# A change to a kernel

A Trainium2 kernel in Tile. Each change is traced through the code before it is run; then its result is given, and at the end why.

## The inputs

From the reference program:

~~~python
D_MODEL = 1024
BATCH = 1
SEQ = 512
DEPTH = 1
HEAD_DIM = 64
ROPE_THETA = 500000.0
NORM_EPS = 1e-6
Q_BLOCK = 128
MLA_HEADS = 8
MLA_Q_RANK = 256
MLA_KV_RANK = 128
MLA_NOPE_DIM = 64
MLA_ROPE_DIM = 32
MLA_V_DIM = 64
MLA_WIDTH = MLA_HEADS * MLA_V_DIM
NSA_HEADS = 8
NSA_KV_GROUPS = 2
NSA_HPG = NSA_HEADS // NSA_KV_GROUPS
NSA_ROPE_DIM = HEAD_DIM // 4
NSA_WIDTH = NSA_HEADS * HEAD_DIM
NSA_KV_WIDTH = NSA_KV_GROUPS * HEAD_DIM
CMP_BLOCK = 32
CMP_STRIDE = 16
CMP_HIDDEN = 2 * HEAD_DIM
SLC_BLOCK = 64
SLC_TOPK = 16
WINDOW = 512
FORCE_SCORE = 1e9
MIX_WIDTH = MLA_WIDTH + NSA_WIDTH
D_FF = 4 * D_MODEL
IN_SIZES = (MLA_Q_RANK, MLA_KV_RANK, MLA_ROPE_DIM, NSA_WIDTH, 6 * NSA_KV_WIDTH, 3 * NSA_HEADS)
IN_COLS = MLA_Q_RANK + MLA_KV_RANK + MLA_ROPE_DIM + NSA_WIDTH + 6 * NSA_KV_WIDTH + 3 * NSA_HEADS
kernel_name = 'hymba_mla_nsa_hybrid_layer'
_drawn_inputs = setup_inputs
def setup_inputs(seed: int = 0) -> dict:
    key = jax.random.key(seed)
    keys = jax.random.split(key, 32)
    f32 = jnp.float32
    L = DEPTH
    flat = CMP_BLOCK * HEAD_DIM
    def w(i, shape, fan_in):
        return jax.random.normal(keys[i], shape, f32) * fan_in ** -0.5
    def gain(i, shape):
        return 1.0 + 0.02 * jax.random.normal(keys[i], shape, f32)
    def small(i, shape, s=0.01):
        return s * jax.random.normal(keys[i], shape, f32)
    return {
        'x': jax.random.normal(keys[0], (BATCH, SEQ, D_MODEL), f32),
        'g_mix_norm': gain(1, (L, D_MODEL)),
        'w_in': w(2, (L, D_MODEL, IN_COLS), D_MODEL),
        'g_cq': gain(3, (L, MLA_Q_RANK)),
        'w_uq': w(4, (L, MLA_Q_RANK, MLA_HEADS * (MLA_NOPE_DIM + MLA_ROPE_DIM)), MLA_Q_RANK),
        'g_ckv': gain(5, (L, MLA_KV_RANK)),
        'w_ukv': w(6, (L, MLA_KV_RANK, MLA_HEADS * (MLA_NOPE_DIM + MLA_V_DIM)), MLA_KV_RANK),
        'cmp_pe_k': small(7, (L, CMP_BLOCK, HEAD_DIM), 0.1),
        'cmp_w1_k': w(8, (L, flat, CMP_HIDDEN), flat),
        'cmp_b1_k': small(9, (L, CMP_HIDDEN)),
        'cmp_w2_k': w(10, (L, CMP_HIDDEN, HEAD_DIM), CMP_HIDDEN),
        'cmp_b2_k': small(11, (L, HEAD_DIM)),
        'cmp_pe_v': small(12, (L, CMP_BLOCK, HEAD_DIM), 0.1),
        'cmp_w1_v': w(13, (L, flat, CMP_HIDDEN), flat),
        'cmp_b1_v': small(14, (L, CMP_HIDDEN)),
        'cmp_w2_v': w(15, (L, CMP_HIDDEN, HEAD_DIM), CMP_HIDDEN),
        'cmp_b2_v': small(16, (L, HEAD_DIM)),
        'g_out_mla': gain(17, (L, MLA_WIDTH)),
        'g_out_nsa': gain(18, (L, NSA_WIDTH)),
        'w_o': w(19, (L, MIX_WIDTH, D_MODEL), MIX_WIDTH),
        'g_mlp_norm': gain(20, (L, D_MODEL)),
        'w_up': w(21, (L, D_MODEL, D_FF), D_MODEL),
        'w_down': w(22, (L, D_FF, D_MODEL), D_FF),
        'g_final': gain(23, (D_MODEL,)),
    }
def setup_inputs(seed=0):
    import zlib
    import numpy as np
    out = dict(_drawn_inputs(seed))
    spreads = {}
    factors = {'g_cq': 5.883,
     'g_ckv': 3.03,
     'cmp_pe_k': 5.823,
     'cmp_b1_k': 34.396,
     'cmp_b2_k': 64.0,
     'cmp_b1_v': 8.0,
     'cmp_b2_v': 3.538,
     'g_out_mla': 20.79,
     'g_out_nsa': 20.706,
     'g_mlp_norm': 10.763,
     'g_final': 8.268}
    for name, (base, spread) in spreads.items():
        noise = np.random.default_rng([zlib.crc32(name.encode()), seed]).standard_normal(out[name].shape)
        drawn = base * np.exp(spread * noise) if base else spread * noise
        out[name] = __import__('jax').numpy.asarray(drawn.astype(out[name].dtype))
    for name, factor in factors.items():
        out[name] = (out[name] * factor).astype(out[name].dtype)
    return out
~~~

## The kernel

This version passes the check below. Parts that the changes do not touch are left out, as marked.

~~~python
import math
from contextlib import ExitStack
import numpy as np
import concourse.bass as bass
import concourse.tile as tile
from concourse import mybir
from concourse._compat import with_exitstack
F32 = mybir.dt.float32
R32 = mybir.dt.float32r
AF = mybir.ActivationFunctionType
ALU = mybir.AluOpType
PSUM = bass.MemoryType.PSUM
P = 128
D = 1024
T = 512
NT = T // P
KD = D // P
# ... lines 18 to 20 left out
C_Q = [(416, 928)]
C_KV = [(1184, 1312), (1440, 1568), (1312, 1440), (1568, 1696)]
C_CMP = [(928, 1184), (1696, 1720)]
C_MLA = [(0, 416)]
K_ID = 0
K_NH = 128
K_MASK = 129
K_CMPM = 641
K_CM = 769
K_SM = 897
K_CN = 1025
# ... lines 32 to 38 stand in the diff
V_OM = 11
V_ON = 15
V_MLP = 19
# ... lines 42 to 44 left out
V_END = 189
@with_exitstack
def layer(ctx, tc, x, w_in, w_uq, w_ukv, w1k, w2k, w1v, w2v, w_o, w_up, w_down, g_final, consts, vecs, out):
    nc = tc.nc
    sync = nc.sync
# ... lines 50 to 56 stand in the diff
        if eng is nc.scalar:
            if scale is None:
                nc.scalar.copy(dst, src)
            else:
                nc.scalar.activation(dst, src, AF.Copy, scale=scale)
        elif eng is nc.gpsimd:
            nc.gpsimd.tensor_scalar(dst, src, 1.0 if scale is None else scale, 1.0, op0=ALU.mult, op1=ALU.mult)
        elif scale is None:
            nc.vector.tensor_copy(dst, src)
        else:
            nc.vector.tensor_scalar(dst, src, scale, None, op0=ALU.mult)
    def split(hi, lo, src, eng=None, scale=None, lo_eng=None):
        hi_of(eng or nc.scalar, hi, src, scale)
# ... lines 70 to 76 stand in the diff
        nc.tensor.matmul(o, a_lo, b_hi, start=False, stop=last)
    def rsqrt_mean(dst, ss, n):
        w = ss.shape[1]
        t = glob.tile([P, 4], F32, tag="rsq", name="rsq", bufs=4)
        nc.vector.tensor_scalar(t[:, :w], ss, 1.0 / n, EPS, op0=ALU.mult, op1=ALU.add)
        nc.gpsimd.tensor_tensor(dst, t[:, :w], cst[:, K_NH:K_NH + 1].to_broadcast([P, w]), op=ALU.pow)
    def rope(eng, v, cc, sn, half, pool, tag):
        n, h = v.shape[0], v.shape[1]
        a = pool.tile([P, h, 2 * half], F32, tag=tag + "a", name="ra", bufs=2)
        b = pool.tile([P, h, 2 * half], F32, tag=tag + "b", name="rb", bufs=2)
        def tab(t, lo, hi):
            return t[:, lo:hi].unsqueeze(1).to_broadcast([n, h, hi - lo])
        eng.tensor_tensor(a[:n], v, tab(cc, 0, 2 * half), op=ALU.mult)
        eng.tensor_tensor(b[:n, :, 0:half], v[:, :, half:2 * half], tab(sn, 0, half), op=ALU.mult)
        eng.tensor_tensor(b[:n, :, half:2 * half], v[:, :, 0:half], tab(sn, half, 2 * half), op=ALU.mult)
        eng.tensor_tensor(v, a[:n], b[:n], op=ALU.add)
    cst = glob.tile([P, K_END], F32, name="cst")
    vec = glob.tile([P, V_END], F32, name="vec")
    xs = glob.tile([P, NT, D], F32, name="xs")
    small = glob.tile([P, 80], F32, name="small")
    idr = glob.tile([P, P], R32, name="idr")
    ident = cst[:, K_ID:K_ID + P]
    def col(at, n=4):
        return small[:, at:at + n]
    ss, rs, rs8 = col(0), col(4), col(8)
    x_t = x.rearrange("b (t p) d -> p (b t) d", p=P)
    nsa = ctx.enter_context(tc.tile_pool(name="nsa", **reuse))
    def ring(tag, name, shape):
        t = nsa.tile([P, {"q": 2048, "k": 2176, "v": 2048}[tag]], R32, tag=tag, name=name, bufs=1 if tag == "v" else 2)
        n = shape[0] * shape[1]
        return t[:, 0:n].rearrange("p (a b) -> p a b", a=shape[0])
    qt = [ring("q", f"qt{g}", (4, T)) for g in range(2)]
# ... lines 109 to 151 stand in the diff
        def transpose_x(t):
            s = slice(t * P, (t + 1) * P)
            for c in range(2):
                b = bank("B", "xt_ps")
                for j in range(4):
# ... lines 157 to 194 stand in the diff
                 cst[:, K_SN + 16 * t:K_SN + 16 * t + 16], 8, p1, "rk")
            kh = p1.tile([P, 4, 2, 64], R32, tag="us", name="kh", bufs=2)
            kl = p1.tile([P, 4, 2, 64], R32, tag="us2", name="kl", bufs=2)
            src = kf[:, 0].unsqueeze(2).to_broadcast([P, 4, 2, 64])
            nc.vector.tensor_copy(kh, src)
# ... lines 200 to 229 stand in the diff
                s = slice(64 * g, 64 * g + 64)
# ... lines 231 to 255 stand in the diff
            nc.scalar.activation(w_, w_, AF.Exp, scale=-2.0 * math.sqrt(2.0 / math.pi))
# ... lines 257 to 283 stand in the diff
    def weights_of(sums, gate, name):
        r = wk.tile([P, 4], F32, tag="rg", name=name, bufs=6)
        nc.vector.tensor_scalar(r, sums, 1e-30, None, op0=ALU.max)
        nc.vector.reciprocal(r, r)
        if gate is not None:
# ... lines 289 to 300 stand in the diff
            pr = wk.tile([P, T], F32, tag="pr", name="pr", bufs=NPR)
            prs.append(pr)
            if br == 0:
                cuts = [(32, 32 + max(L, 256))]
            elif i < 3:
                cuts = [(0, 32 + L)]
            else:
                cuts = [(0, 272), (272, 544)]
            mx = wk.tile([P, 2], F32, tag="mx", name="mx", bufs=8)
            for n, (a, b) in enumerate(cuts):
                S = bank("A", "s_ps")
                nc.tensor.matmul(S[:, :b - a], qs, ka[:, brg, a:b], start=True, stop=False)
                nc.tensor.matmul(S[:, :b - a], qs, kb[:, brg, a:b], start=False, stop=True)
                k0 = max(a, 32)
                k1 = min(b, 32 + L)
                init = 3e38 if n == 0 else mx[:, 0:1]
                nc.vector.tensor_tensor_reduce(pr[:, k0 - 32:k1 - 32], S[:, k0 - a:k1 - a],
# ... lines 318 to 331 stand in the diff
            for h in range(4):
                nc.tensor.transpose(b[:, h * P:(h + 1) * P], prs[h][:, j * P:(j + 1) * P], ident)
            ph = wk.tile([P, 512], R32, tag="ph", name="ph", bufs=NPH)
            pl = wk.tile([P, 512], R32, tag="pl", name="pl", bufs=NPH)
            split(ph, pl, b)
            nc.tensor.matmul(ot, vc[:, 4 * j + brg, :], ph, start=(j == 0), stop=False)
            nc.tensor.matmul(ot, vc[:, 4 * j + brg, :], pl, start=False, stop=(j == i))
        yv = yn[:, i, 256 * g:256 * g + 256].rearrange("p (h d) -> p h d", h=4)
        r = weights_of(sums[:, 0:4], sg[:, i, 8 * (br + 1) + 4 * g:8 * (br + 1) + 4 * g + 4], "rg")
        add_heads(ot, r, yv, br == 0)
        if br == 1:
            b = bank("F", "pct_ps")
# ... lines 344 to 428 stand in the diff
        rv = raw[:, 0:768].rearrange("p (k n) -> p k n", k=2)
        sync.dma_start(rv, w_uq[0, :, 384 * hg:384 * hg + 384].rearrange("(k p) n -> p k n", p=P))
        for k in range(2):
            split(wuh[:, k], wul[:, k], rv[:, k], scale=vec[:, V_CQ + k:V_CQ + k + 1])
# ... lines 433 to 494 stand in the diff
    def load_wo(part, vcol):
        ws = []
        for c in range(2):
            h = ring("q", "woh", (4, 512))
            l = ring("k", "wol", (4, 512))
            for k in range(4):
# ... lines 501 to 511 stand in the diff
    def out_proj(part, t, c, w, yh, yl, tag):
        o = bank(tag, "wo_ps")
        for k in range(4):
            s = slice(k * P, (k + 1) * P)
            mm3(o, yh[:, s], yl[:, s], w[c][0][:, k], w[c][1][:, k], k == 0, k == 3)
# ... lines 517 to 540 stand in the diff
    for c in range(2):
        for t in range(NT):
            out_proj(0, t, c, w, yth[:, t], ytl[:, t], "A")
            cs = slice(512 * c, 512 * c + 512)
            b = bank("B", "ht_ps")
# ... lines 546 to 559 left out
    def load_up(c0):
        h = ring("q", "uh", (KD, 256))
        l = ring("k", "ul", (KD, 256))
        for k2 in range(KD // 2):
            raw = mp.tile([P, 2, 256], F32, tag="wr", name="ur", bufs=8)
# ... lines 565 to 587 left out
    for half in range(2):
        sq = []
        for f2 in range(NF // 2):
            h, l = load_up(half * 2048 + f2 * 256)
            os_ = [bank("A", "up_ps") for e in range(2)]
            parts = 2 if half == 0 and f2 == 0 else 1
            n = T // parts
            for part in range(parts):
                ts = slice(part * n, part * n + n)
# ... lines 597 to 600 left out
            for e in range(2):
                re = mp.tile([P, T], F32, tag="re", name="re", bufs=2)
                nc.scalar.activation(re, os_[e], AF.Relu)
                ah = mp.tile([P, T], R32, tag="ah", name="ah", bufs=17)
                al = mp.tile([P, T], R32, tag="al", name="al", bufs=17)
                nc.scalar.activation(ah, re, AF.Square)
                nc.vector.tensor_tensor(re, re, re, op=ALU.mult)
                nc.vector.tensor_tensor(al, re, ah.bitcast(F32), op=ALU.subtract)
# ... lines 609 to 615 stand in the diff
                s = slice(t * P, (t + 1) * P)
                h, l = ws[f // 4]
                mm3(acc[t], sq[f][0][:, s], sq[f][1][:, s], h[:, f % 4], l[:, f % 4], f == 0, f == NF - 1)
            def add(t):
                nc.vector.scalar_tensor_tensor(xs[:, t, cs], acc[t], r4[:, t:t + 1], xs[:, t, cs],
# ... lines 621 to 638 left out
def _constants():
# ... lines 640 to 642 left out
        ang = (pos.astype(f)[:, None] * inv[None, :]).astype(f)
        c, s = np.cos(ang).astype(f), np.sin(ang).astype(f)
        return np.concatenate([c, c], 1), np.concatenate([-s, s], 1)
# ... lines 646 to 651 stand in the diff
        q = i * P + r
        bad = (16 * n[None, :] + 31 > q[:, None]) | (n[None, :] == 31)
        a[:, K_CMPM + 32 * i:K_CMPM + 32 * i + 32] = np.where(bad, f(BIG), f(0))
        c, s = tables(q, 32)
        a[:, K_CM + 32 * i:K_CM + 32 * i + 32] = c
# ... lines 657 to 668 left out
    for at, name in ((V_MIX, "g_mix_norm"), (V_CQ, "g_cq"), (V_CKV, "g_ckv"), (V_OM, "g_out_mla"),
                     (V_ON, "g_out_nsa"), (V_MLP, "g_mlp_norm"), (V_B1, "cmp_b1_k"), (V_B1 + 1, "cmp_b1_v")):
        v = np.asarray(i[name])[0].reshape(-1, P).T
        a[:, at:at + v.shape[1]] = v
    for kv, c in enumerate("kv"):
# ... lines 674 to 678 left out
def kernel(**inputs):
# ... lines 680 to 685 left out
    for name, a in given:
        arrays[f"in_{name}"] = a
        args.append(nc.dram_tensor(f"in_{name}", a.shape, mybir.dt.from_np(a.dtype), kind="ExternalInput").ap())
    args.append(nc.dram_tensor("out_0", (1, T, D), F32, kind="ExternalOutput").ap())
# ... lines 690 to 693 left out
~~~

## The check

Each version is built for the chip and then run in the instruction-level simulator with its race detector on. The run must end, and the outputs must be finite and agree with the reference within bounds. A version can fail by a data race, a semaphore race, a deadlock, NaN or inf, wrong values, a read of memory that it has not written, or a refusal by the build. The simulator fills memory that was never written with NaN and refuses most reads of bytes that still belong to an earlier tile. Tile gives a tile its slot at its first write; tiles of one tag take their slots in the order in which the code first writes them, while other ready work may be reordered; a deadlock over slots is found when the kernel is built.

## Change 1, to the kernel above

~~~diff
--- before.py
+++ after.py
@@ -32,7 +32,8 @@
 K_SN = 1089
 K_CC = 1153
 K_SC = 1169
-K_END = 1185
+K_FOLD = 1185
+K_END = 1249
 V_MIX = 0
 V_CQ = 8
 V_CKV = 10
@@ -50,7 +51,8 @@
     reuse = {"bufs": 1, "reuse_waits": "tile"}
     glob = ctx.enter_context(tc.tile_pool(name="glob", **reuse))
     ps = ctx.enter_context(tc.tile_pool(name="ps", bufs=1, space=PSUM))
-    banks = {"A": 3, "B": 2, "C": 1, "F": 2}
+    NPR, NPH, NW = 8, 2, 12
+    banks = {"A": 2, "B": 2, "C": 1, "F": 2, "W": 1}
     def bank(tag, name):
         return ps.tile([P, 512], F32, tag=tag, name=name, bufs=banks[tag])
     def hi_of(eng, dst, src, scale=None):
@@ -70,7 +72,7 @@
         if scale is None:
             (lo_eng or nc.vector).tensor_tensor(lo, src, hi.bitcast(F32), op=ALU.subtract)
         else:
-            nc.vector.scalar_tensor_tensor(lo, src, scale, hi.bitcast(F32), op0=ALU.mult, op1=ALU.subtract)
+            (lo_eng or nc.vector).scalar_tensor_tensor(lo, src, scale, hi.bitcast(F32), op0=ALU.mult, op1=ALU.subtract)
     def mm3(o, a_hi, a_lo, b_hi, b_lo, first, last):
         nc.tensor.matmul(o, a_hi, b_hi, start=first, stop=False)
         nc.tensor.matmul(o, a_hi, b_lo, start=False, stop=False)
@@ -109,43 +111,33 @@
     ka = ring("k", "ka", (4, 32 + T))
     kb = ring("k", "kb", (4, 32 + T))
     vc = ring("v", "vc", (16, P))
-    vbd = [nsa.tile([P, 4, 64], F32, name=f"vbd{g}") for g in range(2)]
+    vbd = [nsa.tile([P, 260], F32, name=f"vbd{g}") for g in range(2)]
     sg = nsa.tile([P, NT, 24], F32, name="sg")
     u1 = nsa.tile([P, NT, 416], F32, name="u1")
-    p1b = tc.alloc_tile_pool(name="p1b", **reuse)
-    xth = p1b.tile([P, KD, T], R32, name="xth")
-    xtl = p1b.tile([P, KD, T], R32, name="xtl")
-    cf = p1b.tile([P, NT, 256], F32, name="cf")
-    wmh = p1b.tile([P, KD, 416], R32, name="wmh")
-    wml = p1b.tile([P, KD, 416], R32, name="wml")
-    def project(his, los, n, t, name, tag):
-        o = bank(tag, name)
-        s = slice(t * P, (t + 1) * P)
-        for k in range(KD):
-            mm3(o[:, :n], xth[:, k, s], xtl[:, k, s], his[k][:, :n], los[k][:, :n], k == 0, k == KD - 1)
-        return o
-    with tc.tile_pool(name="p1a", side="right", **reuse) as p1:
+    with tc.tile_pool(name="p1", side="right", **reuse) as p1:
+        xth = p1.tile([P, KD, T], R32, name="xth")
+        xtl = p1.tile([P, KD, T], R32, name="xtl")
+        cf = p1.tile([P, NT, 256], F32, name="cf")
+        def project(his, los, n, t, name, tag):
+            o = bank(tag, name)
+            s = slice(t * P, (t + 1) * P)
+            for k in range(KD):
+                mm3(o[:, :n], xth[:, k, s], xtl[:, k, s], his[k][:, :n], los[k][:, :n], k == 0, k == KD - 1)
+            return o
         def load_x(t):
             sync.dma_start(xs[:, t, :], x_t[:, t, :])
-        def load_w(cols, name, per, between=None):
+        def load_w(cols, name, k0=0, k1=KD):
             n = sum(b - a for a, b in cols)
-            raws = []
-            for k0 in range(0, KD, per):
-                raw = p1.tile([P, 2, 512], F32, tag="wraw", name=name + "raw", bufs=2)
-                raws.append(raw)
+            his, los = [], []
+            for k in range(k0, k1):
+                raw = p1.tile([P, 512], F32, tag="wraw", name=name + "raw", bufs=6)
                 at = 0
                 for a, b in cols:
-                    sync.dma_start(raw[:, 0:per, at:at + b - a],
-                                   w_in[0, k0 * P:(k0 + per) * P, a:b].rearrange("(k p) n -> p k n", p=P))
+                    sync.dma_start(raw[:, at:at + b - a], w_in[0, k * P:(k + 1) * P, a:b])
                     at += b - a
-                for j in range(per):
-                    yield k0 + j, raw[:, j, :n], n
-        def split_w(gen, name):
-            his, los = [], []
-            for k, raw, n in gen:
-                h = p1.tile([P, 512], R32, tag="wh", name=name + "h", bufs=9)
-                l = p1.tile([P, 512], R32, tag="wl", name=name + "l", bufs=9)
-                split(h[:, :n], l[:, :n], raw, scale=vec[:, V_MIX + k:V_MIX + k + 1])
+                h = p1.tile([P, 512], R32, tag="wh", name=name + "h", bufs=NW)
+                l = p1.tile([P, 512], R32, tag="wl", name=name + "l", bufs=NW)
+                split(h[:, :n], l[:, :n], raw[:, :n], scale=vec[:, V_MIX + k:V_MIX + k + 1])
                 his.append(h)
                 los.append(l)
             return his, los, n
@@ -157,38 +149,25 @@
                     k = 4 * c + j
                     nc.tensor.transpose(b[:, j * P:(j + 1) * P], xs[:, t, k * P:(k + 1) * P], ident)
                 split(xth[:, 4 * c:4 * c + 4, s], xtl[:, 4 * c:4 * c + 4, s], b.rearrange("p (k m) -> p k m", k=4))
-            junk = p1.tile([P, D], F32, tag="junk", name="junk", bufs=1)
+            junk = p1.tile([P, 8, 2, 64], R32, tag="us", name="junk", bufs=2).rearrange("p a b c -> p (a b c)")
             nc.scalar.activation(junk, xs[:, t, :], AF.Square, accum_out=ss[:, t:t + 1])
             rsqrt_mean(rs[:, t:t + 1], ss[:, t:t + 1], D)
             nc.vector.tensor_scalar(rs8[:, t:t + 1], rs[:, t:t + 1], -0.125, None, op0=ALU.mult)
-        load_x(0)
-        sync.dma_start(cst[:, 0:K_MASK], consts[:, 0:K_MASK])
-        sync.dma_start(vec, vecs)
-        transpose_x(0)
-        w = split_w(load_w(C_Q, "wq", 1), "wq")
-        for t in range(1, NT):
-            load_x(t)
-        sync.dma_start(cst[:, K_MASK:], consts[:, K_MASK:])
-        nc.vector.tensor_copy(idr, ident)
-        for t in range(NT):
-            if t > 0:
-                transpose_x(t)
-            o = project(*w, t, "q_ps", "A")
+        def post_q(t, o):
             qf = p1.tile([P, 8, 64], F32, tag="uf", name="qf", bufs=2)
             nc.scalar.activation(qf.rearrange("p h d -> p (h d)"), o, AF.Copy, scale=rs8[:, t:t + 1])
             rope(nc.gpsimd, qf[:, :, 0:16], cst[:, K_CN + 16 * t:K_CN + 16 * t + 16],
                  cst[:, K_SN + 16 * t:K_SN + 16 * t + 16], 8, p1, "rq")
             qs = p1.tile([P, 8, 2, 64], R32, tag="us", name="qs", bufs=2)
             split(qs[:, :, 0, :], qs[:, :, 1, :], qf, eng=nc.gpsimd)
+            yield
             for g in range(2):
                 b = bank("F", "qt_ps")
                 for j in range(4):
                     nc.tensor.transpose(b.bitcast(R32)[:, j * P:(j + 1) * P],
                                         qs[:, 4 * g + j].rearrange("p a d -> p (a d)"), idr)
                 nc.scalar.copy(qt[g][:, :, t * P:(t + 1) * P], b.rearrange("p (k m) -> p k m", k=4))
-        w = split_w(load_w(C_KV, "wkv", 2), "wkv")
-        for t in range(NT):
-            o = project(*w, t, "kv_ps", "A")
+        def post_kv(t, o):
             kf = p1.tile([P, 2, 4, 64], F32, tag="uf", name="kf", bufs=2)
             nc.scalar.activation(kf.rearrange("p a b d -> p (a b d)"), o, AF.Copy, scale=rs[:, t:t + 1])
             rope(nc.gpsimd, kf[:, 0, :, 0:16], cst[:, K_CN + 16 * t:K_CN + 16 * t + 16],
@@ -200,30 +179,28 @@
             nc.vector.tensor_tensor(kl, src, kh.bitcast(F32), op=ALU.subtract)
             vt = vc[:, 4 * t:4 * t + 4, :]
             split(vt[:, :, 0:64], vt[:, :, 64:128], kf[:, 1], eng=nc.gpsimd, lo_eng=nc.gpsimd)
+            yield
             for srct, dst in ((kh, ka), (kl, kb)):
                 b = bank("F", "kt_ps")
                 for j in range(4):
                     nc.tensor.transpose(b.bitcast(R32)[:, j * P:(j + 1) * P],
                                         srct[:, j].rearrange("p a d -> p (a d)"), idr)
                 nc.scalar.copy(dst[:, :, 32 + t * P:32 + (t + 1) * P], b.rearrange("p (k m) -> p k m", k=4))
-        w = split_w(load_w(C_CMP, "wc", 2), "wc")
-        for t in range(NT):
-            o = project(*w, t, "c_ps", "A")
+        def post_c(t, o):
             nc.scalar.activation(cf[:, t, :], o[:, 0:256], AF.Copy, scale=rs[:, t:t + 1])
             gl = p1.tile([P, 24], F32, tag="gl", name="gl", bufs=2)
             nc.vector.tensor_scalar(gl, o[:, 256:280], rs[:, t:t + 1], None, op0=ALU.mult)
             nc.scalar.activation(gl, gl, AF.Exp, scale=-1.0)
             nc.vector.tensor_scalar(gl, gl, 1.0, None, op0=ALU.add)
             nc.vector.reciprocal(sg[:, t, :], gl)
-    yp = tc.alloc_tile_pool(name="yp", side="right", **reuse)
-    yn = yp.tile([P, NT, 512], F32, name="yn")
-    wk = tc.alloc_tile_pool(name="wk", side="right", **reuse)
-    NPR, NPH = 8, 3
-    with tc.tile_pool(name="cmp", side="right", **reuse) as cp:
-        for kv in range(2):
-            xx = cp.tile([P, 3 * T + 32], F32, tag="xw", name="xw", bufs=1)
+            yield
+        def post_m(t, o):
+            nc.scalar.activation(u1[:, t, :], o[:, :416], AF.Copy, scale=rs[:, t:t + 1])
+            yield
+        def compressed(kv):
+            xx = p1.tile([P, 3 * T + 32], F32, tag="xw", name="xw", bufs=2)
             nc.gpsimd.memset(xx[:, 2 * T:], 0.0)
-            b = bank("F", "cw_ps")
+            b = bank("W", "cw_ps")
             for t in range(NT):
                 nc.tensor.transpose(b[:, t * P:(t + 1) * P], cf[:, t, kv * P:(kv + 1) * P], ident)
             for g in range(2):
@@ -231,25 +208,27 @@
                 nc.vector.tensor_copy(xx[0:64, g * T:(g + 1) * T], b[s, :])
                 nc.scalar.copy(xx[64:128, g * T:(g + 1) * T - 1], b[s, 1:])
             nc.gpsimd.tensor_copy(xx[:, 2 * T:2 * T + 32:2], vec[:, V_PE + 16 * kv:V_PE + 16 * kv + 16])
-            w2 = cp.tile([P, 64], F32, tag="w2", name="w2", bufs=1)
+            w2 = p1.tile([P, 64], F32, tag="w2", name="w2", bufs=2)
             sync.dma_start(w2, (w2k, w2v)[kv][0])
-            hp = bank("F", "hid_ps")
+            yield
+            hp = bank("W", "hid_ps")
             for i4 in range(4):
-                w1 = wk.tile([P, 4, P], F32, tag="wor", name="w1", bufs=2)
+                w1 = p1.tile([P, 512], F32, tag="wraw", name="w1", bufs=6).rearrange("p (i n) -> p i n", i=4)
                 sync.dma_start(w1, (w1k, w1v)[kv][0, 512 * i4:512 * i4 + 512].rearrange("(i p) n -> p i n", p=P))
                 for j in range(4):
                     i = 4 * i4 + j
                     nc.tensor.matmul(hp[0:96, 0:P], xx[:, 2 * i:2 * i + 16 * 95 + 1:16], w1[:, j, :],
                                      start=(i == 0), stop=(i == 15))
-            hs = cp.tile([96, P], F32, tag="hs", name="hs", bufs=1)
+            hs = p1.tile([96, P], F32, tag="hs", name="hs", bufs=2)
             nc.scalar.copy(hs, hp[0:96, 0:P])
-            ht = bank("F", "hidt_ps")
+            yield
+            ht = bank("W", "hidt_ps")
             nc.tensor.transpose(ht[:, 0:96], hs, ident[0:96, 0:96])
-            bc = cp.tile([P, 1], F32, tag="bc", name="bc", bufs=1)
+            bc = p1.tile([P, 1], F32, tag="bc", name="bc", bufs=2)
             nc.vector.tensor_tensor(bc, ht[:, 64:65], vec[:, V_B1 + kv:V_B1 + kv + 1], op=ALU.add)
-            z = cp.tile([P, 64], F32, tag="z", name="z", bufs=1)
+            z = p1.tile([P, 64], F32, tag="z", name="z", bufs=2)
             nc.vector.tensor_scalar(z, ht[:, 0:64], bc, None, op0=ALU.add)
-            w_ = cp.tile([P, 64], F32, tag="gw", name="gw", bufs=1)
+            w_ = p1.tile([P, 64], F32, tag="gw", name="gw", bufs=2)
             nc.vector.tensor_tensor(w_, z, z, op=ALU.mult)
             nc.vector.tensor_scalar(w_, w_, 0.044715, 1.0, op0=ALU.mult, op1=ALU.add)
             nc.vector.tensor_tensor(w_, w_, z, op=ALU.mult)
@@ -257,27 +236,68 @@
             nc.vector.tensor_scalar(w_, w_, 1.0, None, op0=ALU.add)
             nc.vector.reciprocal(w_, w_)
             nc.vector.tensor_tensor(z, z, w_, op=ALU.mult)
-            op = bank("F", "cmp_ps")
+            yield
+            op = bank("W", "cmp_ps")
             nc.tensor.matmul(op[0:64, 0:64], z, w2, start=True, stop=True)
-            kc = cp.tile([64, 1, 64], F32, tag="kc", name="kc", bufs=1)
+            kc = p1.tile([64, 1, 64], F32, tag="kc", name="kc", bufs=2)
             nc.vector.tensor_tensor(kc[:, 0, :], op[0:64, 0:64], vec[0:64, V_B2 + 64 * kv:V_B2 + 64 * kv + 64],
                                     op=ALU.add)
             if kv == 0:
-                rope(nc.vector, kc[:, :, 0:16], cst[0:64, K_CC:K_CC + 16], cst[0:64, K_SC:K_SC + 16], 8, cp, "rc")
-                kch = cp.tile([64, 2, 64], R32, name="kch")
-                kcl = cp.tile([64, 2, 64], R32, name="kcl")
+                rope(nc.vector, kc[:, :, 0:16], cst[0:64, K_CC:K_CC + 16], cst[0:64, K_SC:K_SC + 16], 8, p1, "rc")
+                kch = p1.tile([64, 2, 64], R32, name="kch")
+                kcl = p1.tile([64, 2, 64], R32, name="kcl")
                 src = kc.to_broadcast([64, 2, 64])
                 nc.vector.tensor_copy(kch, src)
                 nc.vector.tensor_tensor(kcl, src, kch.bitcast(F32), op=ALU.subtract)
+                yield
                 for srct, dst in ((kch, ka), (kcl, kb)):
-                    b = bank("F", "kct_ps")
+                    b = bank("W", "kct_ps")
                     nc.tensor.transpose(b.bitcast(R32)[:, 0:64], srct.rearrange("p a d -> p (a d)"), idr[0:64, 0:64])
                     nc.scalar.copy(dst[:, 2:4, 0:32], b[:, 0:64].rearrange("p (g n) -> p g n", g=2))
             else:
                 for g in range(2):
                     nc.gpsimd.memset(vbd[g], 0.0)
                     for h in range(4):
-                        nc.vector.tensor_copy(vbd[g][32 * h:32 * h + 32, h, :], kc[32 * g:32 * g + 32, 0, :])
+                        nc.vector.tensor_copy(vbd[g][32 * h:32 * h + 32, 64 * h:64 * h + 64], kc[32 * g:32 * g + 32, 0, :])
+                        nc.gpsimd.memset(vbd[g][32 * h:32 * h + 32, 256 + h:257 + h], 1.0)
+        load_x(0)
+        sync.dma_start(cst[:, 0:K_MASK], consts[:, 0:K_MASK])
+        sync.dma_start(vec, vecs)
+        transpose_x(0)
+        w = load_w(C_Q, "wq", 0, 4)
+        load_x(1)
+        v = load_w(C_Q, "wq", 4, 8)
+        w = w[0] + v[0], w[1] + v[1], v[2]
+        load_x(2)
+        load_x(3)
+        sync.dma_start(cst[:, K_MASK:], consts[:, K_MASK:])
+        nc.vector.tensor_copy(idr, ident)
+        chunks = [(C_Q, "wq", post_q), (C_KV, "wkv", post_kv), (C_CMP, "wc", post_c), (C_MLA, "wm", post_m)]
+        before = None
+        cmps = []
+        for n, (cols, name, post) in enumerate(chunks):
+            for t in range(NT):
+                o = project(*w, t, name + "_ps", "A")
+                if n == 0 and t < NT - 1:
+                    transpose_x(t + 1)
+                if before is not None:
+                    next(before, None)
+                before = post(t, o)
+                next(before)
+                if t == 1 and n < 3:
+                    following = load_w(chunks[n + 1][0], chunks[n + 1][1])
+                if n == 3:
+                    if t == 0:
+                        cmps = [compressed(0), compressed(1)]
+                    for g in cmps:
+                        next(g, None)
+            w = following
+        for i in range(2):
+            for g in cmps:
+                next(g, None)
+    yp = tc.alloc_tile_pool(name="yp", side="right", **reuse)
+    yn = yp.tile([P, NT, 512], F32, name="yn")
+    wk = tc.alloc_tile_pool(name="wk", side="right", **reuse)
     ym = yp.tile([P, NT, 512], F32, name="ym")
     def mask_for(L):
         return cst[:, K_MASK + 512 - L:K_MASK + 512]
@@ -289,12 +309,11 @@
             nc.vector.tensor_tensor(r, r, gate, op=ALU.mult)
         return r
     def unit_nsa(i, g, br):
+        yield
         L = (i + 1) * P
         brg = 2 * br + g
         sums = wk.tile([P, 8], F32, tag="sums", name="sums", bufs=4)
-        pc = None
-        if br == 1:
-            pc = wk.tile([P, 4, 32], F32, tag="pc", name="pc", bufs=2)
+        pc = wk.tile([P, 4, 32], F32, tag="pc", name="pc", bufs=2) if br == 1 else None
         prs = []
         for h in range(4):
             qs = qt[g][:, h, i * P:(i + 1) * P]
@@ -318,14 +337,15 @@
                                                mask_for(L)[:, k0 - 32:k1 - 32], 1.0, init, ALU.add, ALU.min,
                                                mx[:, n:n + 1])
                 if a == 0:
-                    mc = wk.tile([P, 1], F32, tag="mc", name="mc", bufs=8)
                     nc.vector.tensor_tensor_reduce(pc[:, h, :], S[:, 0:32],
                                                    cst[:, K_CMPM + 32 * i:K_CMPM + 32 * i + 32], 1.0, 0.1 * BIG,
-                                                   ALU.add, ALU.min, mc)
-                    nc.scalar.activation(pc[:, h, :], pc[:, h, :], AF.Exp, bias=mc, scale=-1.0,
-                                         accum_out=sums[:, 4 + h:5 + h])
+                                                   ALU.add, ALU.min, sums[:, 4 + h:5 + h])
             m = mx[:, len(cuts) - 1:len(cuts)]
             nc.scalar.activation(pr[:, :L], pr[:, :L], AF.Exp, bias=m, scale=-1.0, accum_out=sums[:, h:h + 1])
+        if br == 1:
+            nc.gpsimd.tensor_tensor(pc, pc, sums[:, 4:8].unsqueeze(2).to_broadcast([P, 4, 32]), op=ALU.subtract)
+            nc.scalar.activation(pc, pc, AF.Exp, scale=-1.0)
+        yield
         ot = bank("C", "ot_ps")
         for j in range(i + 1):
             b = bank("B", "pt_ps")
@@ -344,85 +364,81 @@
             nc.tensor.transpose(b[:, 0:P], pc.rearrange("p h n -> p (h n)"), ident)
             pct = wk.tile([P, P], F32, tag="pct", name="pct", bufs=2)
             nc.scalar.copy(pct, b[:, 0:P])
-            nc.tensor.matmul(b[:, 256:512], pct, vbd[g].rearrange("p h d -> p (h d)"), start=True, stop=True)
-            r = weights_of(sums[:, 4:8], sg[:, i, 4 * g:4 * g + 4], "rc")
+            nc.tensor.matmul(b[:, 128:388], pct, vbd[g], start=True, stop=True)
+            r = weights_of(b[:, 384:388], sg[:, i, 4 * g:4 * g + 4], "rc")
             od = wk.tile([P, 4, 64], F32, tag="od", name="od", bufs=1)
-            nc.vector.tensor_tensor(od, b[:, 256:512].rearrange("p (h d) -> p h d", h=4),
+            nc.vector.tensor_tensor(od, b[:, 128:384].rearrange("p (h d) -> p h d", h=4),
                                     r.unsqueeze(2).to_broadcast([P, 4, 64]), op=ALU.mult)
             nc.gpsimd.tensor_tensor(yv, yv, od, op=ALU.add)
+        yield
     def add_heads(ot, r, yv, first):
         os_ = wk.tile([P, 512], F32, tag="os", name="os", bufs=2)
         nc.scalar.copy(os_, ot)
         b = bank("F", "o_ps")
         for h in range(4):
-            nc.tensor.transpose(b[:, h * P:(h + 1) * P], os_[:, h * P:(h + 1) * P], ident)
-        ow = wk.tile([P, 4, 2, 64], F32, tag="ow", name="ow", bufs=2)
-        nc.vector.tensor_tensor(ow.rearrange("p h a d -> p h (a d)"), b.rearrange("p (h n) -> p h n", h=4),
-                                r.unsqueeze(2).to_broadcast([P, 4, P]), op=ALU.mult)
+            nc.tensor.matmul(b[:, 64 * h:64 * h + 64], os_[:, h * P:(h + 1) * P], cst[:, K_FOLD:K_FOLD + 64],
+                             start=True, stop=True)
+        bv = b[:, 0:256].rearrange("p (h d) -> p h d", h=4)
+        rb = r.unsqueeze(2).to_broadcast([P, 4, 64])
         if first:
-            nc.gpsimd.tensor_tensor(yv, ow[:, :, 0, :], ow[:, :, 1, :], op=ALU.add)
+            nc.vector.tensor_tensor(yv, bv, rb, op=ALU.mult)
         else:
-            nc.gpsimd.tensor_tensor(yv, yv, ow[:, :, 0, :], op=ALU.add)
-            nc.gpsimd.tensor_tensor(yv, yv, ow[:, :, 1, :], op=ALU.add)
-    for br in range(2):
-        for i in range(NT):
-            for g in range(2):
-                unit_nsa(i, g, br)
-    for k2 in range(KD // 2):
-        raw = p1b.tile([P, 2, 416], F32, tag="wmraw", name="wmraw", bufs=1)
-        sync.dma_start(raw, w_in[0, 256 * k2:256 * k2 + 256, 0:416].rearrange("(k p) n -> p k n", p=P))
-        for j in range(2):
-            k = 2 * k2 + j
-            split(wmh[:, k], wml[:, k], raw[:, j], scale=vec[:, V_MIX + k:V_MIX + k + 1])
-    for t in range(NT):
-        o = project([wmh[:, k] for k in range(KD)], [wml[:, k] for k in range(KD)], 416, t, "m_ps", "F")
-        nc.scalar.activation(u1[:, t, :], o[:, :416], AF.Copy, scale=rs[:, t:t + 1])
-    p1b.release()
-    ml = tc.alloc_tile_pool(name="ml", **reuse)
+            ow = wk.tile([P, 4, 64], F32, tag="ow", name="ow", bufs=2)
+            nc.vector.tensor_tensor(ow, bv, rb, op=ALU.mult)
+            nc.gpsimd.tensor_tensor(yv, yv, ow, op=ALU.add)
     s2, r2, rq = col(16, 8), col(24, 8), col(32)
-    cth = ml.tile([P, 3, T], R32, name="cth")
-    ctl = ml.tile([P, 3, T], R32, name="ctl")
-    kp = ml.tile([P, NT, 96], F32, name="kp")
-    nc.gpsimd.memset(kp, 0.0)
-    for t in range(NT):
-        jq = ml.tile([P, 256], F32, tag="jq", name="jq", bufs=1)
-        nc.scalar.activation(jq, u1[:, t, 0:256], AF.Square, accum_out=s2[:, t:t + 1])
-        nc.scalar.activation(jq[:, 0:128], u1[:, t, 256:384], AF.Square, accum_out=s2[:, 4 + t:5 + t])
-    rsqrt_mean(r2[:, 0:4], s2[:, 0:4], 256)
-    rsqrt_mean(r2[:, 4:8], s2[:, 4:8], 128)
-    nc.vector.tensor_scalar(rq, r2[:, 0:4], -(96.0 ** -0.5), None, op0=ALU.mult)
-    for t in range(NT):
-        nc.vector.tensor_scalar(u1[:, t, 256:384], u1[:, t, 256:384], r2[:, 4 + t:5 + t], None, op0=ALU.mult)
-        b = bank("F", "ct_ps")
-        for j in range(3):
-            nc.tensor.transpose(b[:, j * P:(j + 1) * P], u1[:, t, j * P:(j + 1) * P], ident)
-        s = slice(t * P, (t + 1) * P)
-        split(cth[:, :, s], ctl[:, :, s], b[:, 0:384].rearrange("p (k m) -> p k m", k=3))
-        nc.gpsimd.tensor_copy(kp[:, t, 64:96], u1[:, t, 384:416])
-        rope(nc.gpsimd, kp[:, t:t + 1, 64:96], cst[:, K_CM + 32 * t:K_CM + 32 * t + 32],
-             cst[:, K_SM + 32 * t:K_SM + 32 * t + 32], 16, ml, "rp")
-    kmh = [ml.tile([96, T], R32, name=f"kmh{i}") for i in range(2)]
-    kml = [ml.tile([96, T], R32, name=f"kml{i}") for i in range(2)]
-    b = bank("F", "kp_ps")
-    for t in range(NT):
-        nc.tensor.transpose(b[0:96, t * P:(t + 1) * P], kp[:, t, :], ident)
-    for i in range(2):
-        split(kmh[i][64:96, :], kml[i][64:96, :], b[64:96, :])
-    wkh = ml.tile([P, 2, 8, 64], R32, name="wkh")
-    wkl = ml.tile([P, 2, 8, 64], R32, name="wkl")
-    raw = ml.tile([P, 1024], F32, tag="raw", name="wkraw", bufs=1)
-    sync.dma_start(raw, w_ukv[0])
-    rv = raw.rearrange("p (h a d) -> p a h d", h=8, a=2)
-    for a in range(2):
-        split(wkh[:, a], wkl[:, a], rv[:, a], scale=vec[:, V_CKV:V_CKV + 1])
-    vm = ml.tile([P, NT, 8, 2, 64], R32, name="vm")
-    for t in range(NT):
-        s = slice(t * P, (t + 1) * P)
-        o = bank("F", "v_ps")
-        mm3(o, cth[:, 2, s], ctl[:, 2, s], wkh[:, 1].rearrange("p h d -> p (h d)"),
-            wkl[:, 1].rearrange("p h d -> p (h d)"), True, True)
-        split(vm[:, t, :, 0, :], vm[:, t, :, 1, :], o.rearrange("p (h d) -> p h d", h=8))
-    for hg in range(2):
+    m = {}
+    def latents():
+        ml = m["pool"] = tc.alloc_tile_pool(name="ml", **reuse)
+        cth = ml.tile([P, 3, T], R32, name="cth")
+        ctl = ml.tile([P, 3, T], R32, name="ctl")
+        kp = ml.tile([P, NT, 96], F32, name="kp")
+        nc.gpsimd.memset(kp, 0.0)
+        for t in range(NT):
+            jq = ml.tile([P, 256], F32, tag="jq", name="jq", bufs=1)
+            nc.scalar.activation(jq, u1[:, t, 0:256], AF.Square, accum_out=s2[:, t:t + 1])
+            nc.scalar.activation(jq[:, 0:128], u1[:, t, 256:384], AF.Square, accum_out=s2[:, 4 + t:5 + t])
+        rsqrt_mean(r2[:, 0:4], s2[:, 0:4], 256)
+        rsqrt_mean(r2[:, 4:8], s2[:, 4:8], 128)
+        nc.vector.tensor_scalar(rq, r2[:, 0:4], -(96.0 ** -0.5), None, op0=ALU.mult)
+        for t in range(NT):
+            nc.vector.tensor_scalar(u1[:, t, 256:384], u1[:, t, 256:384], r2[:, 4 + t:5 + t], None, op0=ALU.mult)
+            b = bank("W", "ct_ps")
+            for j in range(3):
+                nc.tensor.transpose(b[:, j * P:(j + 1) * P], u1[:, t, j * P:(j + 1) * P], ident)
+            s = slice(t * P, (t + 1) * P)
+            split(cth[:, :, s], ctl[:, :, s], b[:, 0:384].rearrange("p (k m) -> p k m", k=3))
+            nc.gpsimd.tensor_copy(kp[:, t, 64:96], u1[:, t, 384:416])
+            rope(nc.gpsimd, kp[:, t:t + 1, 64:96], cst[:, K_CM + 32 * t:K_CM + 32 * t + 32],
+                 cst[:, K_SM + 32 * t:K_SM + 32 * t + 32], 16, ml, "rp")
+            if t % 2 == 1:
+                yield
+        kmh = [ml.tile([96, T], R32, name=f"kmh{i}") for i in range(2)]
+        kml = [ml.tile([96, T], R32, name=f"kml{i}") for i in range(2)]
+        b = bank("W", "kp_ps")
+        for t in range(NT):
+            nc.tensor.transpose(b[0:96, t * P:(t + 1) * P], kp[:, t, :], ident)
+        for i in range(2):
+            split(kmh[i][64:96, :], kml[i][64:96, :], b[64:96, :])
+        wkh = ml.tile([P, 2, 8, 64], R32, name="wkh")
+        wkl = ml.tile([P, 2, 8, 64], R32, name="wkl")
+        raw = ml.tile([P, 1024], F32, tag="raw", name="wkraw", bufs=1)
+        sync.dma_start(raw, w_ukv[0])
+        rv = raw.rearrange("p (h a d) -> p a h d", h=8, a=2)
+        for a in range(2):
+            split(wkh[:, a], wkl[:, a], rv[:, a], scale=vec[:, V_CKV:V_CKV + 1])
+        m.update(cth=cth, ctl=ctl, kmh=kmh, kml=kml, wkh=wkh, wkl=wkl)
+        vm = m["vm"] = ml.tile([P, NT, 8, 2, 64], R32, name="vm")
+        for t in range(NT):
+            s = slice(t * P, (t + 1) * P)
+            o = bank("W", "v_ps")
+            mm3(o, cth[:, 2, s], ctl[:, 2, s], wkh[:, 1].rearrange("p h d -> p (h d)"),
+                wkl[:, 1].rearrange("p h d -> p (h d)"), True, True)
+            split(vm[:, t, :, 0, :], vm[:, t, :, 1, :], o.rearrange("p (h d) -> p h d", h=8))
+            if t % 2 == 1:
+                yield
+    def queries(hg):
+        ml, cth, ctl = m["pool"], m["cth"], m["ctl"]
         wuh = ml.tile([P, 2, 384], R32, tag="wuh", name="wuh", bufs=1)
         wul = ml.tile([P, 2, 384], R32, tag="wul", name="wul", bufs=1)
         raw = ml.tile([P, 1024], F32, tag="raw", name="wuraw", bufs=1)
@@ -433,62 +449,68 @@
         qm = ml.tile([P, NT, 4, 96], F32, tag="qm", name="qm", bufs=1)
         for t in range(NT):
             s = slice(t * P, (t + 1) * P)
-            o = bank("F", "qm_ps")
+            o = bank("W", "qm_ps")
             for k in range(2):
                 mm3(o[:, 0:384], cth[:, k, s], ctl[:, k, s], wuh[:, k], wul[:, k], k == 0, k == 1)
             nc.scalar.activation(qm[:, t].rearrange("p h d -> p (h d)"), o[:, 0:384], AF.Copy, scale=rq[:, t:t + 1])
             rope(nc.gpsimd, qm[:, t, :, 64:96], cst[:, K_CM + 32 * t:K_CM + 32 * t + 32],
                  cst[:, K_SM + 32 * t:K_SM + 32 * t + 32], 16, ml, "rm")
-        for hh in range(4):
-            h = 4 * hg + hh
-            if hh % 2 == 0:
-                kps = bank("F", "km_ps")
-                c = slice(64 * h, 64 * h + 128)
-                mm3(kps, wkh[:, 0].rearrange("p h d -> p (h d)")[:, c], wkl[:, 0].rearrange("p h d -> p (h d)")[:, c],
-                    cth[:, 2, :], ctl[:, 2, :], True, True)
-                for e in range(2):
-                    split(kmh[e][0:64, :], kml[e][0:64, :], kps[64 * e:64 * e + 64, :])
-            kh, kl = kmh[h % 2], kml[h % 2]
-            b = bank("F", "qmt_ps")
-            for t in range(NT):
-                nc.tensor.transpose(b[0:96, t * P:(t + 1) * P], qm[:, t, hh, :], ident)
-            qh = ml.tile([96, T], R32, tag="qh", name="qh", bufs=2)
-            ql = ml.tile([96, T], R32, tag="ql", name="ql", bufs=2)
-            split(qh, ql, b[0:96, :])
-            sums = wk.tile([P, 8], F32, tag="sums", name="sums", bufs=4)
-            prs = []
-            for i in range(NT):
-                L = (i + 1) * P
-                N = max(L, 256)
-                S = bank("A", "s_ps")
-                s = slice(i * P, (i + 1) * P)
-                mm3(S[:, :N], qh[:, s], ql[:, s], kh[:, :N], kl[:, :N], True, True)
-                pr = wk.tile([P, T], F32, tag="pr", name="pr", bufs=NPR)
-                mx = wk.tile([P, 2], F32, tag="mx", name="mx", bufs=8)
-                nc.vector.tensor_tensor_reduce(pr[:, :L], S[:, :L], mask_for(L), 1.0, 3e38, ALU.add, ALU.min,
-                                               mx[:, 0:1])
-                nc.scalar.activation(pr[:, :L], pr[:, :L], AF.Exp, bias=mx[:, 0:1], scale=-1.0,
-                                     accum_out=sums[:, i:i + 1])
-                prs.append(pr)
-            ot = bank("C", "ot_ps")
-            for j in range(NT):
-                b = bank("B", "pt_ps")
-                n = (NT - j) * P
-                for i in range(j, NT):
-                    nc.tensor.transpose(b[:, (i - j) * P:(i - j + 1) * P], prs[i][:, j * P:(j + 1) * P], ident)
-                ph = wk.tile([P, 512], R32, tag="ph", name="ph", bufs=NPH)
-                pl = wk.tile([P, 512], R32, tag="pl", name="pl", bufs=NPH)
-                split(ph[:, :n], pl[:, :n], b[:, :n])
-                v = vm[:, j, h].rearrange("p a d -> p (a d)")
-                nc.tensor.matmul(ot[:, j * P:], v, ph[:, :n], start=(j == 0), stop=False)
-                nc.tensor.matmul(ot[:, j * P:], v, pl[:, :n], start=False, stop=(j == NT - 1))
-            r = weights_of(sums[:, 0:4], None, "rm")
-            add_heads(ot, r, ym[:, :, 64 * h:64 * h + 64], True)
+            yield
+        m["qm", hg] = qm
+    def unit_mla(h):
+        ml, cth, ctl, kmh, kml, wkh, wkl, vm = (m[n] for n in ("pool", "cth", "ctl", "kmh", "kml", "wkh", "wkl", "vm"))
+        qm = m["qm", h // 4]
+        if h % 2 == 0:
+            kps = bank("F", "km_ps")
+            c = slice(64 * h, 64 * h + 128)
+            mm3(kps, wkh[:, 0].rearrange("p h d -> p (h d)")[:, c], wkl[:, 0].rearrange("p h d -> p (h d)")[:, c],
+                cth[:, 2, :], ctl[:, 2, :], True, True)
+            for e in range(2):
+                split(kmh[e][0:64, :], kml[e][0:64, :], kps[64 * e:64 * e + 64, :])
+        kh, kl = kmh[h % 2], kml[h % 2]
+        b = bank("F", "qmt_ps")
+        for t in range(NT):
+            nc.tensor.transpose(b[0:96, t * P:(t + 1) * P], qm[:, t, h % 4, :], ident)
+        qh = ml.tile([96, T], R32, tag="qh", name="qh", bufs=2)
+        ql = ml.tile([96, T], R32, tag="ql", name="ql", bufs=2)
+        split(qh, ql, b[0:96, :])
+        yield
+        sums = wk.tile([P, 8], F32, tag="sums", name="sums", bufs=4)
+        prs = []
+        for i in range(NT):
+            L = (i + 1) * P
+            N = max(L, 256)
+            S = bank("A", "s_ps")
+            s = slice(i * P, (i + 1) * P)
+            mm3(S[:, :N], qh[:, s], ql[:, s], kh[:, :N], kl[:, :N], True, True)
+            pr = wk.tile([P, T], F32, tag="pr", name="pr", bufs=NPR)
+            mx = wk.tile([P, 2], F32, tag="mx", name="mx", bufs=8)
+            nc.vector.tensor_tensor_reduce(pr[:, :L], S[:, :L], mask_for(L), 1.0, 3e38, ALU.add, ALU.min,
+                                           mx[:, 0:1])
+            nc.scalar.activation(pr[:, :L], pr[:, :L], AF.Exp, bias=mx[:, 0:1], scale=-1.0,
+                                 accum_out=sums[:, i:i + 1])
+            prs.append(pr)
+        yield
+        ot = bank("C", "ot_ps")
+        for j in range(NT):
+            b = bank("B", "pt_ps")
+            n = (NT - j) * P
+            for i in range(j, NT):
+                nc.tensor.transpose(b[:, (i - j) * P:(i - j + 1) * P], prs[i][:, j * P:(j + 1) * P], ident)
+            ph = wk.tile([P, 512], R32, tag="ph", name="ph", bufs=NPH)
+            pl = wk.tile([P, 512], R32, tag="pl", name="pl", bufs=NPH)
+            split(ph[:, :n], pl[:, :n], b[:, :n])
+            v = vm[:, j, h].rearrange("p a d -> p (a d)")
+            nc.tensor.matmul(ot[:, j * P:], v, ph[:, :n], start=(j == 0), stop=False)
+            nc.tensor.matmul(ot[:, j * P:], v, pl[:, :n], start=False, stop=(j == NT - 1))
+        r = weights_of(sums[:, 0:4], None, "rm")
+        add_heads(ot, r, ym[:, :, 64 * h:64 * h + 64], True)
+        yield
     ny, ry = col(40, 8), col(48, 8)
     sh, r4 = col(56, 8), col(64)
     def norm_y(y, part):
         for t in range(NT):
-            jy = wk.tile([P, 512], F32, tag="pr", name="jy", bufs=NPR)
+            jy = wk.tile([P, 512], R32, tag="yh", name="jy", bufs=1)
             at = 4 * part + t
             nc.scalar.activation(jy, y[:, t], AF.Square, accum_out=ny[:, at:at + 1])
             rsqrt_mean(ry[:, at:at + 1], ny[:, at:at + 1], 512)
@@ -501,11 +523,11 @@
                 raw = wk.tile([P, 4, P], F32, tag="wor", name="wor", bufs=2).rearrange("p a b -> p (a b)")
                 r0 = 512 * part + P * k
                 sync.dma_start(raw, w_o[0, r0:r0 + P, 512 * c:512 * c + 512])
-                split(h[:, k], l[:, k], raw, scale=vec[:, vcol + k:vcol + k + 1])
+                split(h[:, k], l[:, k], raw, eng=nc.gpsimd, lo_eng=nc.gpsimd, scale=vec[:, vcol + k:vcol + k + 1])
             ws.append((h, l))
         return ws
-    def transpose_y(y, t, yh, yl):
-        b = bank("B", "yt_ps")
+    def transpose_y(y, t, yh, yl, tag):
+        b = bank(tag, "yt_ps")
         for k in range(4):
             nc.tensor.transpose(b[:, k * P:(k + 1) * P], y[:, t, k * P:(k + 1) * P], ident)
         split(yh, yl, b)
@@ -517,24 +539,60 @@
         at = 4 * part + t
         cs = slice(512 * c, 512 * c + 512)
         nc.vector.scalar_tensor_tensor(xs[:, t, cs], o, ry[:, at:at + 1], xs[:, t, cs], op0=ALU.mult, op1=ALU.add)
-    norm_y(yn, 1)
-    w = load_wo(1, V_ON)
-    for t in range(NT):
-        yh = wk.tile([P, 512], R32, tag="ph", name="yh", bufs=NPH)
-        yl = wk.tile([P, 512], R32, tag="pl", name="yl", bufs=NPH)
-        transpose_y(yn, t, yh, yl)
-        for c in range(2):
-            out_proj(1, t, c, w, yh, yl, "F")
+    def nsa_out(ts, w):
+        for t in ts:
+            yh = wk.tile([P, 512], R32, tag="yh", name="yh", bufs=1)
+            yl = wk.tile([P, 512], R32, tag="yl", name="yl", bufs=1)
+            transpose_y(yn, t, yh, yl, "W")
+            for c in range(2):
+                out_proj(1, t, c, w, yh, yl, "W")
+    def steps(*parts):
+        for p in parts:
+            yield from p
+    def once(f, *a):
+        f(*a)
+        yield
+    units = [lambda i=i, g=g, br=br: unit_nsa(i, g, br) for br in range(2) for i in range(NT) for g in range(2)]
+    units += [lambda h=h: unit_mla(h) for h in range(8)]
+    between = {}
+    def at(step, *gens):
+        between.setdefault(step, []).extend(gens)
+    lat = latents()
+    q0, q1 = queries(0), queries(1)
+    for st in range(5):
+        at(st, lat)
+    for st in (6, 8, 10, 12, 13):
+        at(st, q0)
+    for st in (18, 19, 20, 20, 20):
+        at(st, q1)
+    out_w = {}
+    at(19, once(norm_y, yn, 1))
+    at(19, once(lambda: out_w.update(w=load_wo(1, V_ON))))
+    for t, st in enumerate((21, 22, 24, "end")):
+        at(st, once(lambda t=t: nsa_out([t], out_w["w"])))
+    live = []
+    for s in range(len(units) + 2):
+        for g in between.get(s, []):
+            next(g, None)
+        if s < len(units):
+            live.append(units[s]())
+            next(live[s])
+        if 1 <= s <= len(units):
+            next(live[s - 1])
+        if s >= 2:
+            next(live[s - 2], None)
+    for g in between.get("end", []):
+        next(g, None)
     w = load_wo(0, V_OM)
     norm_y(ym, 0)
-    ml.release()
+    m["pool"].release()
     wo = ctx.enter_context(tc.tile_pool(name="wo", **reuse))
     hth = wo.tile([P, KD, T], R32, name="hth")
     htl = wo.tile([P, KD, T], R32, name="htl")
     yth = ring("v", "yth", (4, 512))
     ytl = wo.tile([P, 4, 512], R32, name="ytl")
     for t in range(NT):
-        transpose_y(ym, t, yth[:, t], ytl[:, t])
+        transpose_y(ym, t, yth[:, t], ytl[:, t], "B")
     wk.release()
     yp.release()
     mp = ctx.enter_context(tc.tile_pool(name="mlp", side="right", **reuse))
@@ -609,7 +667,7 @@
                 sq.append((ah, al))
         for c in range(2):
             cs = slice(512 * c, 512 * c + 512)
-            acc = [bank(("AAAC", "BBFF")[c][t], "dn_ps") for t in range(NT)]
+            acc = [bank(("AACW", "BBFF")[c][t], "dn_ps") for t in range(NT)]
             last = half == 1 and c == 1
             ws = []
             def down(t, f):
@@ -646,6 +704,7 @@
     a = np.zeros((P, K_END), f)
     a[:, K_ID:K_ID + P] = np.eye(P, dtype=f)
     r = np.arange(P)
+    a[r, K_FOLD + r % 64] = 1
     a[:, K_MASK + 384:K_MASK + 512] = np.where(r[None, :] > r[:, None], f(BIG), f(0))
     n = np.arange(32)
     for i in range(NT):
~~~

### Trace

1. Hunks in diff order.
- Constants: `K_FOLD` = 1185, `K_END` = 1249.
- Banks: A 2, B 2, C 1, F 2, W 1. NPH is 2, NW is 12.
- `split`: `lo_eng` now also serves the scaled form.
- `vbd` becomes [P, 260]. Pool p1b merges into p1 (right side). Tags wraw 6, wh/wl 12; `junk` moves to tag us.
- Posts and `compressed` become generators; the MLA projection moves up as chunk 4.
- `unit_nsa`: the compressed minimum goes to `sums[:, 4+h]`, the subtraction to gpsimd, the row sums to matmul columns 256:260.
- `add_heads`: transposes become fold matmuls.
- MLA becomes `latents`, `queries`, `unit_mla`, driven by a three-stage loop over 24 units.
- `nsa_out`, `load_wo` and `norm_y` move into that loop; the MLP `acc` uses "AACW".

2. PSUM. 2+2+1+2+1 = 8 banks, and the Trainium skill's PSUM page gives 8 per partition. `acc` takes A, A, C, W and B, B, F, F, matching the counts. Every W user in `compressed`, `latents`, `queries` and `nsa_out` makes its last read before its next `yield`, so one W bank is never held across an interleave. Closed.

3. Fold. `a[r, K_FOLD + r % 64] = 1` gives fold[p, d] = 1 for p = d and p = d+64. The matmul gives out[q, d] = os_[d, q] + os_[64+d, q], the hi and lo halves. `cst[:, K_MASK:]` is loaded up to 1249, so the columns are written. Four `start=True` matmuls share a bank in disjoint columns and none accumulates later, so clearing the bits costs nothing. Closed.

4. Compressed branch. `b[:, 128:388]` ends at byte 1552 of 2048. `pct` is copied out before that matmul. Column 256+h of `vbd` has ones on rows 32h to 32h+31, so `b[:, 384:388]` holds the four row sums. exp(-(pc - min)) equals the old exp(min - pc). For a fully masked row min = 0.1·BIG, every exp is 0, and `max` with 1e-30 keeps r finite. `cuts` has a == 0 only for br == 1, where `pc` exists. The gpsimd subtraction reads only `pc` and `sums`, both in SBUF. Closed.

5. Phase one. `post_q(0)` writes qs0 at t=0; its transposes are written at t=1 after junk2. Tag us has 2 slots, and junk1 is dead by then. Does the early weight load block? At t=1, eight more wh tiles meet 12 slots, so tiles 5 to 8 wait for the projections at t=2 and 3. Those need only bank A and xth/xtl, none of which needs the new weights, and other ready work may be reordered. No cycle. `compressed(0)` needs 5 calls and gets 4+2; its `cf` was fully written in chunk 3 (`post_c`). Columns 511 and 1023 of the upper half of `xx` are unwritten but odd, and the matmul reads even columns only.

6. Space in p1, bytes per partition.
- glob: 5024+768+16384+320+512+128 = 23136.
- nsa: 16384+17408+8192+2112+384+6656 = 51136.
- p1: xth, xtl, cf 36864; wraw 12288; wh and wl 49152; us 8192; us2 4096; uf 4096; rope 3072+256; gl 192; xw 12544; w2, hs, bc 1600; z, gw, kc, kch, kcl 2560; together 134912.
- Sum 209184, against about 208 KiB usable (Trainium skill, SBUF page). It fits.

7. Space in the unit loop. glob and nsa 74272, yp 16384. wk: pr 16384, ph/pl 8192, yh/yl 4096, wor 4096, os 4096, ow 2048, od 1024, pct 1024, pc 1024, small ones 576, together 42560. ml: cth/ctl 12288, kp 1536, jq 1024, rope 512+2048, kmh/kml 8192, wkh/wkl 8192, raw 4096, vm 16384, wuh/wul 6144, qm 6144, qh/ql 8192, together 74752. Sum 207968, which fits.

8. Schedule of helpers. `latents` has 4 yields and is called at steps 0 to 4. `queries(0)` is called 5 times by step 13, so `m["qm", 0]` exists at step 16. `queries(1)` finishes at step 20, before unit 20 (h=4) starts. qm has one slot: the second qm is first written at step 18, while h=2 and h=3 still have to read the first at steps 18 and 19. Is that a cycle? The blocked write holds bank W, but stage 0 of h=2 and h=3 needs only F, qh/ql and kmh/kml. They proceed and release qm. Closed.

9. NSA tail. Unit 15 runs its last stage at s=17. `norm_y(yn, 1)` and `load_wo` come at step 19, so yn is complete and qt, ka, kb have had their last reads written. Closed.

10. The shared key tiles in `unit_mla`. `kmh` and `kml` are two fixed tiles each, not tagged per head. Stage 0, for even h, runs `split(kmh[e][0:64, :], kml[e][0:64, :], kps[64 * e:64 * e + 64, :])` for e = 0 and 1, before the first `yield`. Stage 1 reads them: `mm3(S[:, :N], qh[:, s], ql[:, s], kh[:, :N], kl[:, :N], True, True)`. The driver calls `next(live[s])` first and `next(live[s - 1])` second.
- s=16: h=0 stage 0 writes kmh[0] = head 0, kmh[1] = head 1.
- s=17: h=1 stage 0 writes no keys; h=0 stage 1 reads kmh[0] = head 0, correct.
- s=18: h=2 stage 0 writes kmh[0] = head 2, kmh[1] = head 3. Then h=1 stage 1 reads kmh[1], which holds head 3.
- s=20: h=4 stage 0 writes heads 4 and 5; then h=3 reads head 5.
- s=22: h=6 writes heads 6 and 7; then h=5 reads head 7.
- s=24: no new unit; h=7 reads head 7, correct.

11. Could dependency tracking save it? The tracker orders accesses as the code traces them. The overwrite of kmh[1] is traced before the read by h=1, so the read is made to wait for the new keys. There is no race, only a well-ordered read of the wrong head. The old loop ran head 1 to its end before the head 2 split. Rows 64:96 are the shared rope part and stay right, but the 64 nope rows are another head's.

12. Size. Heads 1, 3 and 5 score their queries against heads 3, 5 and 7, while `vm[:, j, h]` stays their own. The softmax weights are unrelated to the reference's over 64 of 96 dimensions. Three of eight heads of `ym` go wrong, pass `norm_y` and the projection with the enlarged `g_out_mla` (factor 20.79), and enter `xs`. All values stay finite.

13. Rest. `load_wo` now uses gpsimd `scalar_tensor_tensor` on SBUF operands; the Trainium skill does not say whether that form is allowed on this engine, a small risk of refusal. Ring q/k reuse for `load_wo(0)` follows the last `nsa_out`. The MLP tail lines are left out.

14. Ranking. The key overwrite at s=18, 20 and 22 is certain on every schedule and produces finite wrong output. The slot waits of steps 5 and 8 have no cycle, and the space sums fit. The forecast is a run that ends, with values outside the bounds.

Verdict before the run: it gives wrong values (chance of passing: 4 in 100).

### Result

The version was refused by the build.

~~~text
ValueError: I-2907: Engine Pool is invalid for TensorScalarPtr instruction. Must be DVE. A scalar_tensor_tensor runs only on the Vector engine (DVE), and the compiler refuses the program. Use nc.vector.scalar_tensor_tensor
  line 553, in once: f(*a)
  line 570, in <lambda>: at(19, once(lambda: out_w.update(w=load_wo(1, V_ON))))
  line 526, in load_wo: split(h[:, k], l[:, k], raw, eng=nc.gpsimd, lo_eng=nc.gpsimd, scale=vec[:, vcol + k:vcol + k + 1])
  line 75, in split: (lo_eng or nc.vector).scalar_tensor_tensor(lo, src, scale, hi.bitcast(F32), op0=ALU.mult, op1=ALU.subtract)
~~~

## Trying a fix

Step 13 flagged it: line 526, `load_wo`, passes gpsimd as `lo_eng`, and line 75, `split`, issues `scalar_tensor_tensor` there, which the message reserves for DVE. Fixing `split` covers every scaled caller. Step 10's key overwrite is also certain once the build passes, so head h-1 must score before head h's stage 0.

~~~diff
--- before.py
+++ after.py
@@ -73,5 +73,5 @@
             (lo_eng or nc.vector).tensor_tensor(lo, src, hi.bitcast(F32), op=ALU.subtract)
         else:
-            (lo_eng or nc.vector).scalar_tensor_tensor(lo, src, scale, hi.bitcast(F32), op0=ALU.mult, op1=ALU.subtract)
+            nc.vector.scalar_tensor_tensor(lo, src, scale, hi.bitcast(F32), op0=ALU.mult, op1=ALU.subtract)
     def mm3(o, a_hi, a_lo, b_hi, b_lo, first, last):
         nc.tensor.matmul(o, a_hi, b_hi, start=first, stop=False)
@@ -575,9 +575,9 @@
         for g in between.get(s, []):
             next(g, None)
+        if 1 <= s <= len(units):
+            next(live[s - 1])
         if s < len(units):
             live.append(units[s]())
             next(live[s])
-        if 1 <= s <= len(units):
-            next(live[s - 1])
         if s >= 2:
             next(live[s - 2], None)
~~~

The scaled low half returns to the Vector engine, while the high half stays on gpsimd. At s=18, 20 and 22 the odd head now reads its keys before the next pair overwrites them. No tile is added, so the totals of steps 6 and 7 stand. The remaining risks are a slot wait, such as `qm` at step 18, or padding that breaks the space sum; both look unlikely, so a pass is favoured. Chance of passing: 80 in 100.

The patched version passed the check.

The run confirms that the patched version builds and gives values within the bounds; it was not run on a chip. Restoring `nc.vector` cures the refusal, giving up the low half of `load_wo` on gpsimd. The swap gives up tracing a head's stage 0 ahead of the previous head's stage 1. The keys need that order only before the stage 0 of an even head, since the stage 0 of an odd head writes no keys. No run tested the swap alone. The `lo_eng=nc.gpsimd` that `load_wo` passes now has no effect and could be dropped.

## Why change 1 failed

The deciding rule is the message's: this instruction belongs to the Vector engine alone. It comes into force while the program is being built, so no value is computed first. Before the change, the scaled branch of `split` fixed the engine whatever `lo_eng` said, and `load_wo` named no engine.

For the keys, the rule is that Tile keeps the traced order of conflicting accesses to one tile, so a read returns the last write traced before it. The old loop protected the keys by running each head to its end before the next pair was written.

On a chip. The build refuses this version, so no program exists and nothing reaches a chip.

The trace in hindsight. Step 13 went wrong. It saw that "`load_wo` now uses gpsimd `scalar_tensor_tensor`", called this "a small risk of refusal", and step 14 then left it out of the ranking. In the printed kernel every `scalar_tensor_tensor` is on `nc.vector`, even where `lo_eng` existed: the old `split` let `lo_eng` choose only the `tensor_tensor`. That was the hint, and a build refusal precedes any wrong value.

Steps 10 and 11 describe a second fault by reading alone. The refusal hid it, and the patched version mended both together, so no run showed it by itself. The traced order holds all the same: with two `kmh` and `kml` tiles, stage 0 of heads 2, 4 and 6 was traced before stage 1 of heads 1, 3 and 5. The patched version traces stage 1 of the earlier head first. Its pass also bears out steps 5 to 8 in their finding that slots and space are no obstacle.

To carry over. When a change lets a parameter choose the engine of an instruction, follow each call that passes the parameter to the branch it takes, and settle whether that engine accepts that instruction before weighing faults that need a run. Here `scalar_tensor_tensor` was accepted only on the Vector engine.
